# A change to a kernel

A Trainium2 kernel in raw Bass. Each change is traced through the code before it is run; then its result is given, and at the end why.

## The inputs

From the reference program:

~~~python
D_MODEL = 2048
BATCH = 1
SEQ = 512
DEPTH = 1
DEC_BATCH = 8
DEC_SEQ = 8
PAST_LEN = 1024
PAGE_SIZE = 128
HEAD_DIM = 128
ATTN_WIDTH = D_MODEL // 2
N_HEADS = ATTN_WIDTH // HEAD_DIM
LRU_WIDTH = D_MODEL - ATTN_WIDTH
LRU_BLOCKS = 8
LRU_BLOCK_W = LRU_WIDTH // LRU_BLOCKS
LRU_CONV_W = 4
LRU_C = 8.0
D_FF = 3 * D_MODEL
FFN_CONV_W = 3
Q_BLOCK = 128
N_MOD = 6
EPS = 1e-6
SB_SCALE = 1.0 / math.sqrt(HEAD_DIM)
SB_BIAS_INIT = -5.0
N_IN = 3 * ATTN_WIDTH + 2 * LRU_WIDTH
kernel_name = 'hymba_stickbreak_rglru_convffn_step'
~~~

The reference program's inputs, by name, type and shape:

~~~text
x_prompt: float32 [1, 512, 2048]
x_sample: float32 [8, 8, 2048]
c_prompt: float32 [1, 2048]
c_sample: float32 [8, 2048]
cache_k: float32 [1, 80, 128, 8, 128]
cache_v: float32 [1, 80, 128, 8, 128]
page_table: int32 [8, 8]
state_lru_conv: float32 [1, 8, 3, 1024]
state_lru_h: float32 [1, 8, 1024]
state_ffn_conv: float32 [1, 8, 2, 12288]
w_ada: float32 [1, 2048, 12288]
b_ada: float32 [1, 12288]
g_norm1: float32 [1, 2048]
w_in: float32 [1, 2048, 5120]
g_q: float32 [1, 128]
g_k: float32 [1, 128]
b_sb: float32 [1, 8]
w_lru_conv: float32 [1, 4, 1024]
b_lru_conv: float32 [1, 1024]
w_lru_a: float32 [1, 8, 128, 128]
b_lru_a: float32 [1, 8, 128]
w_lru_x: float32 [1, 8, 128, 128]
b_lru_x: float32 [1, 8, 128]
lru_lambda: float32 [1, 1024]
w_out: float32 [1, 2048, 2048]
g_norm2: float32 [1, 2048]
w_up: float32 [1, 2048, 12288]
w_ffn_conv: float32 [1, 3, 12288]
b_ffn_conv: float32 [1, 12288]
w_down: float32 [1, 6144, 2048]
~~~

## The kernel

This version passes the check below. Parts that the changes do not touch are left out, as marked.

~~~python
from contextlib import ExitStack
import concourse.bass as bass
from concourse import mybir
F32 = mybir.dt.float32
F32R = mybir.dt.float32r
I32 = mybir.dt.int32
ALU = mybir.AluOpType
ACT = mybir.ActivationFunctionType
P = 128
D = 2048
KT = D // P
SEQ = 512
NB = 8
NS = 8
SAMP = NB * NS
T = SEQ + SAMP
HALF = T // 2
# ... lines 18 to 20 left out
KB = 8
SLOTS = 4
NFF = 48
G = 6
NG = NFF // G
NM = 96
CB = 10
EPS = 1e-6
SCALE = float(P) ** -0.5
LRU_C = 8.0
V_BADA, V_G1, V_G2 = 0, 96, 112
V_LCW, V_LCB, V_BA, V_BX, V_LAM, V_GQ, V_GK = 128, 160, 168, 176, 184, 192, 193
V_FCW, V_FCB = 256, 544
# ... lines 34 to 39 stand in the diff
        eng.wait_ge(sem, value)
def turns(eng, n, body, straight=1):
    for i in range(straight):
        body(i)
    with eng.Fori(straight, n) as i:
        body(i)
def starts(i):
    return isinstance(i, int) and i == 0
def turn(base, i, per):
    return base + per * i, base // SLOTS + (per // SLOTS) * i
def ffn_up(g, j):
    return B_FFN + 40 * g + 4 * j, B_FFN // SLOTS + 10 * g + j
def ffn_down(g, m):
    return B_FFN + 40 * g + 24 + 4 * m, B_FFN // SLOTS + 10 * g + 6 + m
class Chain:
    def __init__(self, eng, sem):
        self.eng, self.sem, self.start, self.base, self.n = eng, sem, 0, 0, 0
    def enter(self, offset, per):
        self.base, self.per, self.n = offset + self.start, per, 0
# ... lines 59 to 62 left out
    def step(self, ins):
        ins.then_inc(self.sem, 1)
        self.n += 1
    def settle(self):
        self.eng.wait_ge(self.sem, self.base + self.n)
    def link(self, ins):
        self.step(ins)
        self.settle()
def build(nc, x_prompt, x_sample, c_prompt, c_sample, cache_k, cache_v, page_table,
# ... lines 72 to 78 left out
    ctx = ExitStack()
    temps = ExitStack()
    def sb(name, shape, dt=F32):
        return ctx.enter_context(nc.sbuf_tensor(name, shape, dt))
    def tmp(name, shape, dt=F32):
        return temps.enter_context(nc.sbuf_tensor(name, shape, dt))
    names = {}
    def sem(name):
        if name not in names:
            names[name] = ctx.enter_context(nc.semaphore(name))
# ... lines 89 to 96 stand in the diff
        w_lo = [sb(f"w_lo{s}", [P, KB, P], F32R) for s in range(SLOTS)]
        vec = sb("vec", [P, 640])
        mod = sb("mod", [P, NM, CB])
        ident = sb("ident", [P, P])
        neg_later = sb("neg_later", [P, P])
        neg_ones = sb("neg_ones", [P, P])
        before = sb("before", [P, P])
        cs = sb("cs", [P, KT, 2 * CB], F32R)
        eps = sb("eps", [P, 1])
        sel = sb("sel", [2 * CB, CB])
        mod_rows = sb("mod_rows", [2 * CB, 4, P])
        lst = sb("lst", [P, 256])
        lnew = sb("lnew", [P, 288])
        bias_h = sb("bias_h", [P, NH])
        c8 = sb("c8", [P, 2, NL])
        same = sb("same", [SAMP, SAMP])
# ... lines 113 to 123 left out
        qs = tmp("qs", [P, NH, SAMP])
        vs = tmp("vs", [SAMP, NH, P])
        zs = tmp("zs", [P, NH, SAMP])
# ... lines 127 to 139 left out
        ksn = tmp("ksn", [SAMP, P])
# ... lines 141 to 145 left out
        wself = tmp("wself", [SAMP, 512])
# ... lines 147 to 159 left out
        crl = tmp("crl", [P, 3 * P])
        mark2 = temps.pop_all()
        str_ = tmp("str_", [P, 12, P])
        sq2 = tmp("sq2", [P, 2, T])
        xres = tmp("xres", [P, 2, T])
        hp2 = tmp("hp2", [P, 2, SEQ])
        mt2 = tmp("mt2", [P, 2, 1024])
        rs2 = tmp("rs2", [P, T])
        s2 = tmp("s2", [P, KT, CB])
        t64 = tmp("t64", [P, 2, SAMP])
        temps.close()
# ... lines 171 to 179 stand in the diff
        temps.close()
# ... lines 181 to 186 stand in the diff
        up_s = [u[:, 2 + SEQ:].rearrange("p (b t) -> p b t", t=10) for u in up]
        s_raw = [sem(f"raw_loaded{s}") for s in range(SLOTS)]
        hi_done, lo_done, blk_used = sem("hi_done"), sem("lo_done"), sem("block_used")
        wi_v = w_in[0].rearrange("(k p) n -> p k n", p=P)
        wa_v = w_ada[0].rearrange("(k p) n -> p k n", p=P)
        wo_v = w_out[0].rearrange("(k p) n -> p k n", p=P)
        wu_v = w_up[0].rearrange("(k p) n -> p k n", p=P)
        wd_v = w_down[0].rearrange("(k p) n -> p k n", p=P)
        block = ctx.enter_context(nc.Block())
        @block.sync
        def _(sp):
            def load(u, k, view, row, nk, col):
                wait(sp, lo_done, u[0] + (k - SLOTS + 1))
                sp.dma_start(raw[k % SLOTS][:, 0:nk, :],
                             view[:, bass.ds(row, nk), bass.ds(col, P)]).then_inc(s_raw[k % SLOTS], 16)
            def tile(u, k, view, col):
                for h in range(2):
                    load(u, k + h, view, h * KB, KB, col)
# ... lines 205 to 234 left out
            sp.dma_start(xr[0:SAMP, 4, :], x_sample.rearrange("b t d -> (b t) d")).then_inc(x_loaded, 16)
# ... lines 236 to 247 left out
            def lru(i):
                u = turn(B_LRU, i, 16)
                for q in range(4):
                    load(u, 4 * q, wi_v, (q % 2) * KB, KB, 128 * i + (3072, 4096)[q // 2])
                    for r in range(3):
                        n = 3 * q + r
                        load(u, 4 * q + 1 + r, wa_v, (n % 2) * KB, KB, 768 * i + (40 + n // 2) * 128)
# ... lines 255 to 262 left out
            with sp.Fori(0, NG) as g:
                with sp.Fori(0, G) as j:
# ... lines 265 to 267 left out
                with sp.Fori(0, 4) as m:
                    u = ffn_down(g, m)
                    for c in range(4):
                        load(u, c, wd_v, G * g, G, 512 * m + 128 * c)
            for t in range(5):
# ... lines 273 to 275 left out
                sp.dma_start(dst, yr[0:P if t < 4 else SAMP, t % 2, :]).then_inc(sem(f"y_stored{t % 2}"), 16)
# ... lines 277 to 279 left out
        def _(pe):
            def ready(u, k):
                pe.wait_ge(lo_done, u[0] + (k + 1))
            def product(u, k, out, hi, lo, nk=KB, first=True, last=True, k0=0, each=None,
                        between=None):
                ready(u, k)
                s = k % SLOTS
                for kk in range(nk):
                    if between is not None:
                        between(kk)
                    if each is not None:
                        pe.wait_ge(each, k0 + kk + 1)
                    for w, xs in ((w_hi, (hi, lo)), (w_lo, (hi,))):
                        for x in xs:
                            for h in range(2):
                                mm = pe.matmul(out[:, h, :], w[s][:, kk, :], x[:, k0 + kk, h * HALF:(h + 1) * HALF],
                                               start=first and kk == 0 and w is w_hi and x is hi,
# ... lines 297 to 302 stand in the diff
                    for w in (w_hi, w_lo):
                        mm = pe.matmul(ps[0:2 * CB, 4, P * j:P * (j + 1)], cs[:, h * KB + kk, :], w[k % SLOTS][:, kk, :],
                                       start=h == 0 and kk == 0 and w is w_hi,
                                       stop=h == 1 and kk == KB - 1 and w is w_lo)
                mm.then_inc(blk_used, 1)
            def ada_chunk(u, k, j):
                for h in range(2):
                    ada_block(u, k + h, j, h)
            def turn_mod(n, t):
                pe.wait_ge(sem("rows_taken"), t + 1)
                for j in range(n):
# ... lines 314 to 318 left out
            for k in range(KT):
                mm = pe.transpose(ps[:, 0, CB * k:CB * k + CB], cflat[0:CB, D + k * P:D + (k + 1) * P], ident[0:CB, 0:CB])
# ... lines 321 to 323 left out
            for t in range(5):
                pe.transpose(ps[:, 1 + t // 4, (t % 4) * P:(t % 4 + 1) * P], vr[:, t, :], ident[:])
            for t in range(2):
                mm = pe.transpose(ps[:, 3, t * P:(t + 1) * P], lsr[:, t, :], ident[:])
# ... lines 328 to 332 left out
            def squares(k, first, last, ready_sem):
                pe.wait_ge(ready_sem, k + 1)
                for h in range(2):
                    mm = pe.matmul(ps[:, 1 + h, 0:HALF], neg_ones[:], sq[:, k % 2, h * HALF:(h + 1) * HALF],
                                   start=first, stop=last)
                mm.then_inc(sem("squares_used"), 1)
            for k in range(KT):
# ... lines 340 to 343 left out
                for t in range(4):
                    pe.transpose(ps[:, bp, t * P:(t + 1) * P], xr[:, t, k * P:(k + 1) * P], ident[:])
                pe.transpose(ps[:, bs, 0:SAMP], xr[0:SAMP, 4, k * P:(k + 1) * P], ident[0:SAMP, 0:SAMP]).then_inc(sem("x_turned"), 1)
# ... lines 347 to 349 left out
            for kk in (KT - 1,):
                pe.wait_ge(sem("x_taken_p"), kk + 1)
                pe.wait_ge(sem("x_taken_s"), kk + 1)
            def ada(i):
                u = turn(B_ADA, i, 8)
                wait(pe, sem("bank4_taken"), i)
# ... lines 356 to 359 left out
            def scores(i):
                pe.wait_ge(sem("qk_ready"), i)
                pe.wait_ge(sem("rk_taken"), i)
                wait(pe, sem("o_taken"), i - 1)
# ... lines 364 to 366 left out
                pe.matmul(ps[0:SAMP, 4, 384:384 + SAMP], kf[:, SEQ:T], qf[:, SEQ:T], start=True, stop=True) \
# ... lines 368 to 379 left out
            def turn_kv(i):
                for t in range(4):
                    pe.transpose(ps[:, 2, t * P:(t + 1) * P], vf[:, t * P:(t + 1) * P], ident[:])
                for t in range(4):
                    pe.transpose(ps[:, 3, t * P:(t + 1) * P], kf[:, t * P:(t + 1) * P], ident[:])
                pe.transpose(ps[0:SAMP, 4, 128:256], vf[:, SEQ:T], ident[:])
                pe.transpose(ps[0:SAMP, 4, 256:384], kf[:, SEQ:T], ident[:]).then_inc(sem("kv_turned"), 1)
# ... lines 387 to 393 left out
            def head_squares(b0, src, out_sem):
                for h in range(2):
                    mm = pe.matmul(ps[:, b0 + h, 0:HALF], neg_ones[:], src[:, h * HALF:(h + 1) * HALF],
                                   start=True, stop=True)
                mm.then_inc(out_sem, 1)
            def qkv(i):
                u = turn(B_QKV, i, 8)
                first = starts(i)
                wait(pe, sem("v_out"), i)
                each = sem("x1_ready") if first else None
                product(u, 0, gps[0], act_hi, act_lo, last=False, each=each)
                product(u, 1, gps[0], act_hi, act_lo, first=False, k0=KB, each=each)
                pe.wait_ge(sem("bank4_taken"), i + 8)
                ada_chunk(u, 2, 0)
                if not first:
                    scores(i)
                wait(pe, sem("rq_taken"), i)
                product(u, 4, gps[1], act_hi, act_lo, last=False)
# ... lines 412 to 438 left out
            def turn_k(i, h):
# ... lines 440 to 444 left out
                else:
                    wait(pe, sem("kb_taken"), 8 * i)
# ... lines 447 to 449 left out
            def score_k(i, h):
                s, a = h // 2, h % 2
                pe.wait_ge(sem("kb_taken" if a else "ka_taken"), 8 * i + s + 1)
                if h == 0:
                    wait(pe, sem("zc_taken"), i)
                for n in range(4):
                    c = s * 64 + (4 * a + n) * NS
                    mm = pe.matmul(ps[:, 7, c:c + NS], kt_[a][:, n, :], qs[:, 4 * a + n, bass.ds(8 * i, NS)],
                                   start=True, stop=True)
                mm.then_inc(sem("kb_used" if a else "ka_used"), 1)
            def page_sums(i):
                pe.wait_ge(sem("spc_ready"), i)
                wait(pe, sem("o2_taken"), i - 1)
                pe.matmul(ps[:, 6, :], neg_later[:], spc[:], start=True, stop=False)
                pe.matmul(ps[:, 6, :], neg_ones[:], suf[:], start=False, stop=True).then_inc(sem("sums2_mm"), 1)
            def weigh_page(i, s):
# ... lines 466 to 468 left out
                for h in range(NH):
                    mm = pe.matmul(ps[:, 6, h * NS:(h + 1) * NS], vpg[s % 2][:, h, :],
                                   suf[:, s * 64 + h * NS:s * 64 + (h + 1) * NS],
                                   start=s == 0 and h == 0, stop=False, skip_group_check=True)
                mm.then_inc(sem("v_used"), 1)
                if s == PAGES - 1:
                    for h in range(NH):
                        mm = pe.matmul(ps[:, 6, h * NS:(h + 1) * NS], vs[:, h, :],
                                       wself[:, bass.ds(8 * i + (h * SAMP - 8), NS)],
                                       start=False, stop=True, skip_group_check=True)
                    mm.then_inc(sem("o2_mm"), 1)
            def gate(i, which, out_sem):
                for h in range(2):
                    mm = pe.matmul(ps[:, h, 0:HALF], wg[:, which, :], xc[:, h * HALF:(h + 1) * HALF], start=True, stop=True)
                mm.then_inc(sem(out_sem), 1)
            def lru(i):
                u, prev = turn(B_LRU, i, 16), not starts(i)
                def between(q):
                    def f(kk):
                        t = 8 * q + kk
# ... lines 489 to 505 left out
                wait(pe, sem("i_taken"), i)
                for q in range(4):
                    if q == 2:
                        wait(pe, sem("gl_out"), i)
                    product(u, 4 * q, gps[q // 2], act_hi, act_lo, first=q % 2 == 0, last=q % 2 == 1, k0=KB * (q % 2),
# ... lines 511 to 525 left out
            def sum2(m, slot, first, last):
                pe.wait_ge(sem("sq2_ready"), m + 1)
                for h in range(2):
                    mm = pe.matmul(ps[:, 5 + h, 0:HALF], neg_ones[:], sq2[:, slot, h * HALF:(h + 1) * HALF],
                                   start=first, stop=last)
                mm.then_inc(sem("sq2_used"), 1)
            def out(i):
                u = turn(B_OUT, i, 12)
                first = isinstance(i, int)
                for j in range(4):
                    wait(pe, sem("x2_ready"), 4 * i + (j - 1))
                    if first and j == 0:
                        pe.wait_ge(sem("i_taken"), NL)
                    if first and j == 1:
                        pe.wait_ge(sem("gl_out"), NL)
                    k = (0, 2, 6, 8)[j]
                    each = sem("mix_ready") if first and j == 0 else None
                    product(u, k, gps[j % 2], act_hi, act_lo, last=False, each=each)
                    product(u, k + 1, gps[j % 2], act_hi, act_lo, first=False, k0=KB, each=each)
                    if j % 2:
                        if j == 1:
                            pe.wait_ge(sem("bank4_taken"), i + 33)
                        ada_chunk(u, k + 2, j // 2)
                    if not first or j:
                        sum2(4 * i + (j - 1), (j + 1) % 2, first and j == 1, False)
                turn_mod(2, i + 32)
            turns(pe, 4, out)
            sum2(KT - 1, 1, False, True)
            pe.wait_ge(sem("ffn_state_loaded"), 16)
            pe.wait_ge(sem("x2_ready"), KT)
            pe.wait_ge(sem("bank4_taken"), 37)
# ... lines 557 to 581 stand in the diff
                    for c in range(4):
                        if not isinstance(m, int) or m or c >= 2:
                            pe.wait_ge(sem("y_taken"), KT * g + 4 * m + c - 1)
                        product(u, c, gps[c % 2], g_hi, g_lo, nk=G)
                four(0)
                with pe.Fori(1, 4) as m:
                    four(m)
            up_tile(0, 0, each=sem("x3_ready"))
            with pe.Fori(1, G) as j:
                up_tile(0, j)
            down(0)
            with pe.Fori(1, NG) as g:
                with pe.Fori(0, G) as j:
# ... lines 595 to 597 left out
            pe.wait_ge(sem("cv_saved"), 4 * NFF)
            n = 0
            for t in range(5):
                w = P if t < 4 else SAMP
                for q in range(4):
                    if n >= 8:
                        pe.wait_ge(sem("y_odd" if n % 2 else "y_even"), (n - 8) // 2 + 1)
                    for k in range(4):
                        mm = pe.transpose(ps[0:w, n % 8, k * P:(k + 1) * P], X[:, 4 * q + k, t * P:t * P + w], ident[:])
# ... lines 607 to 609 left out
            for q in range(4):
                pe.wait_ge(sem("y_odd" if n % 2 else "y_even"), (n - 8) // 2 + 1)
                for k in range(4):
                    t = 4 * q + k
                    if t < 14:
                        w = min(P, 18 * NM - t * P)
                        mm = pe.transpose(ps[0:w, n % 8, k * P:(k + 1) * P], cvf[:, t * P:t * P + w], ident[:])
# ... lines 617 to 619 left out
        def _(act):
            ch = Chain(act, sem("act_steps"))
            def hi(u, k):
                s = k % SLOTS
                wait(act, blk_used, u[0] + (k - SLOTS + 1))
                act.wait_ge(s_raw[s], 16 * u[1] + 16 * (k // SLOTS + 1))
                act.activation(w_hi[s][:], raw[s][:], ACT.Copy).then_inc(hi_done, 1)
            def used(u, k):
                act.wait_ge(blk_used, u[0] + k)
# ... lines 629 to 632 left out
            act.activation(cs[:, :, 0:CB], ps[:, 0, 0:KT * CB].rearrange("p (k c) -> p k c", c=CB), ACT.Copy) \
               .then_inc(sem("c_hi"), 1)
            act.wait_ge(sem("vecs_turned"), 1)
            act.activation(vec[:, 0:512], ps[:, 1, :], ACT.Copy).then_inc(sem("vecs_taken"), 1)
            act.activation(vec[:, 512:640], ps[:, 2, 0:P], ACT.Copy).then_inc(sem("vecs_taken"), 1)
            u = turn(B_ADA, 0, 8)
            for k in range(SLOTS):
                hi(u, k)
            act.wait_ge(sem("c_taken"), 1)
            for k in range(KT):
                act.wait_ge(sem("x_turned"), k + 1)
                act.activation(X[:, k, 0:SEQ], ps[:, 5 + k % 2, :], ACT.Copy).then_inc(sem("x_taken_p"), 1)
# ... lines 645 to 651 left out
            ch.enter(0, 1)
            ch.link(act.activation(flat2(rs[:]), ps[:, 1:3, 0:HALF], ACT.Ln, bias=eps[:], scale=-1.0 / D))
            act.activation(rs[:], rs[:], ACT.Exp, scale=-0.5).then_inc(sem("rs_ready"), 1)
            ch.advance(1)
            def ada(i):
                u = turn(B_ADA, i, 8)
                for k in range(8):
                    hi(u, k + SLOTS)
            turns(act, 8, ada)
            for k in range(KT):
                act.wait_ge(sem("hp_ready"), k + 1)
                act.activation(act_hi[:, k, 0:SEQ], hp[k % 2], ACT.Identity, bias=mod[:, k, 8:9]).then_inc(sem("x1_hi"), 1)
                if k == 0:
                    act.wait_ge(sem("hs_ready"), 1)
                    act.activation(act_hi[:, :, SEQ:T], mod_t.rearrange("p (k n) -> p k n", n=SAMP), ACT.Copy) \
# ... lines 667 to 677 left out
            def take_v(i):
                act.wait_ge(sem("kv_turned"), i)
                wait(act, sem("o_mm"), i - 1)
                wait(act, sem("v_stored"), 16 * i - 16)
                act.activation(vn[:], ps[:, 2, :].rearrange("p (t d) -> p t d", d=P), ACT.Copy).then_inc(sem("vn_taken"), 1)
            def take_o(i):
                act.wait_ge(sem("o_mm"), i)
                act.activation(X[:, bass.ds(i - 1, 1), 0:SEQ].rearrange("p a n -> p (a n)"), ps[:, 7, :], ACT.Copy).then_inc(sem("o_taken"), 1)
            def qkv(i):
# ... lines 687 to 690 left out
                wait(act, sem("qk_ready"), i)
                act.activation(flat2(sqq[:]), gps[0], ACT.Square).then_inc(sem("q_out"), 1)
                act.activation(flat2(qraw[:]), gps[0], ACT.Copy).then_inc(sem("q_out"), 1)
# ... lines 694 to 702 left out
                act.activation(flat2(sqk[:]), gps[1], ACT.Square).then_inc(sem("k_out"), 1)
                act.activation(flat2(kraw[:]), gps[1], ACT.Copy).then_inc(sem("k_out"), 1)
# ... lines 705 to 711 left out
                act.activation(flat2(vf[:]), gps[0], ACT.Copy).then_inc(sem("v_out"), 1)
                if prev:
                    take_o(i)
                for src, b0, mm, rd, done in ((sqq, 2, "ssq_mm", "rq_taken", "rq_ready"),
# ... lines 716 to 720 left out
                    act.activation(src[:], src[:], ACT.Exp, scale=-0.5).then_inc(sem(done), 1)
# ... lines 722 to 737 left out
            act.activation(wself[:], spc[0:SAMP, :], ACT.Exp).then_inc(sem("self_w"), 1)
# ... lines 739 to 763 left out
            def take_o2(i):
                act.wait_ge(sem("o2_mm"), i)
                act.activation(X[:, 0:NH, bass.ds(NS * i + (SEQ - NS), NS)], ps[:, 6, 0:NH * NS].rearrange("p (h q) -> p h q", q=NS),
                               ACT.Copy).then_inc(sem("o2_taken"), 1)
            def take_keys(i, s):
                act.wait_ge(sem("ka_turned"), 8 * i + (s + 1))
                wait(act, sem("ka_used"), 8 * i + s)
                act.activation(kt_[0][:], ps[:, 5, :].rearrange("p (h k) -> p h k", k=P), ACT.Copy).then_inc(sem("ka_taken"), 1)
            def lru(i):
                u, prev = turn(B_LRU, i, 16), not starts(i)
                take_keys(i, 0)
                if prev:
                    ch.enter(2 * i - 2, 2)
# ... lines 777 to 790 left out
                wait(act, sem("lru_done"), i)
                act.activation(xlp[:, 3:3 + HALF], ps[:, 0, 0:HALF], ACT.Copy).then_inc(sem("xl_out"), 1)
                act.activation(xlp[:, 3 + HALF:3 + SEQ], ps[:, 1, 0:SEQ - HALF], ACT.Copy).then_inc(sem("xl_out"), 1)
                act.activation(xlp_s[:, :, 3:11], ps[:, 1, SEQ - HALF:HALF].rearrange("p (b t) -> p b t", t=NS), ACT.Copy) \
# ... lines 795 to 804 left out
                act.activation(flat2(La[:]), gps[0], ACT.Sigmoid, bias=vec[:, bass.ds(V_BA + i, 1)]).then_inc(sem("r_taken"), 1)
                hi(u, 16)
                used(u, 13)
                act.activation(flat2(gg[:]), gps[1], ACT.Gelu_apprx_tanh).then_inc(sem("gl_out"), 1)
# ... lines 809 to 811 left out
                act.activation(flat2(Lb[:]), gps[0], ACT.Sigmoid, bias=vec[:, bass.ds(V_BX + i, 1)]).then_inc(sem("i_taken"), 1)
# ... lines 813 to 816 left out
            ch.enter(0, 2)
# ... lines 818 to 824 left out
            act.wait_ge(blk_used, B_OUT)
            act.wait_ge(sem("o_taken"), NH)
            act.wait_ge(sem("o2_taken"), NL)
            for k in range(KT):
                if k == KT - 1:
                    act.wait_ge(sem("lru_done"), NL)
                act.activation(act_hi[:, k, :], X[:, k, :], ACT.Copy).then_inc(sem("mix_hi"), 1)
            def out(i):
                u = turn(B_OUT, i, 12)
                for j in range(4):
# ... lines 835 to 841 left out
                    wait(act, sem("sq2_used"), 4 * i + (j - 1))
# ... lines 843 to 846 left out
            act.activation(flat2(rs2[:]), ps[:, 5:7, 0:HALF], ACT.Ln, bias=eps[:], scale=-1.0 / D).then_inc(sem("rs2_taken"), 1)
            act.wait_ge(sem("rs2_taken"), 1)
            act.activation(rs2[:], rs2[:], ACT.Exp, scale=-0.5).then_inc(sem("rs2_ready"), 1)
            act.wait_ge(sem("ffn_state_turned"), 1)
            for q in range(3):
                act.activation(cv[:].rearrange("p r m -> p (r m)")[:, 2 * NM + 512 * q:2 * NM + 512 * (q + 1)],
                               ps[:, (7, 4, 3)[q], :], ACT.Copy).then_inc(sem("cv_taken"), 1)
            for k in range(KT):
                act.wait_ge(sem("hp2_ready"), k + 1)
                act.activation(act_hi[:, k, 0:SEQ], hp2[:, k % 2, :], ACT.Identity, bias=mod[:, 48 + k, 8:9]).then_inc(sem("x3_hi"), 1)
                if k == 0:
# ... lines 858 to 881 stand in the diff
                act.activation(g_hi[:, bass.ds(j, 1), :].rearrange("p a n -> p (a n)"), gp[:], ACT.Copy).then_inc(sem("g_hi_ready"), 1)
            def down(g, last):
                def four(m, end=False):
                    u = ffn_down(g, m)
                    if not end:
                        for c in range(4):
                            hi(u, c + 4)
                with act.Fori(0, 3) as m:
                    four(m)
                four(3, last)
            def group(g, last=False):
                if isinstance(g, int) and g == 0:
                    up_tile(0, 0)
                    with act.Fori(1, G) as j:
                        up_tile(0, j)
                else:
                    with act.Fori(0, G) as j:
                        up_tile(g, j)
                down(g, last)
# ... lines 901 to 904 left out
            for n in range(0, 24, 2):
                act.wait_ge(sem("y_turned"), n + 1)
                t, q = n // 4, n % 4
                w = P if t != 4 else SAMP
                if t < 5:
# ... lines 910 to 912 left out
                    act.activation(dst, ps[0:w, n % 8, :], ACT.Copy).then_inc(sem("y_even"), 1)
                else:
                    act.activation(crt[:, 4 * q:4 * q + 4, :], ps[:, n % 8, :].rearrange("p (a b) -> p a b", b=P), ACT.Copy).then_inc(sem("y_even"), 1)
        @block.vector
        def _(dve):
            ch = Chain(dve, sem("dve_steps"))
            def lo(u, k):
                s = k % SLOTS
                dve.wait_ge(hi_done, u[0] + (k + 1))
                dve.tensor_tensor(w_lo[s][:], raw[s][:], w_hi[s][:].bitcast(F32), ALU.subtract).then_inc(lo_done, 1)
            def take_rows(u, blocks, n):
                dve.wait_ge(blk_used, u[0] + blocks)
                dve.tensor_copy(mod_rows[:, 0:n, :], ps[0:2 * CB, 4, 0:P * n].rearrange("p (a b) -> p a b", b=P)) \
                   .then_inc(sem("rows_taken"), 1)
            def take_mod(n, m0, t, done=True):
                dve.wait_ge(sem("mod_turned"), t + 1)
                ins = dve.tensor_tensor(mod[:, bass.ds(m0, n), :], ps[:, 4, 448:448 + CB * n].rearrange("p (n c) -> p n c", c=CB),
                                        vec[:, bass.ds(m0, n)].unsqueeze(2).to_broadcast([P, n, CB]), ALU.add)
                if done:
# ... lines 932 to 937 left out
            dve.tensor_copy(lst[:], ps[:, 3, 0:256]).then_inc(sem("vecs_taken"), 1)
            u = turn(B_ADA, 0, 8)
            for k in range(SLOTS):
                lo(u, k)
            for k in range(KT):
                dve.wait_ge(sem("x_turned"), k + 1)
                dve.tensor_copy(X[:, k, SEQ:T], ps[:, (7, 3)[k % 2], 0:SAMP]).then_inc(sem("x_taken_s"), 1)
# ... lines 945 to 947 left out
            def ada(i):
                u = turn(B_ADA, i, 8)
                for k in range(8):
                    lo(u, k + SLOTS)
# ... lines 952 to 954 left out
            def modulate(s_, t_, v_, rstd, m_scale, m_shift, v_g, hs_sem):
                k4 = [P, KT, NB, NS]
                ch.link(dve.scalar_tensor_tensor(s_, mod[:, m_scale:m_scale + KT, :], 1.0,
                                                 vec[:, v_g:v_g + KT].unsqueeze(2).to_broadcast([P, KT, CB]), ALU.add, ALU.mult))
                ch.link(dve.tensor_tensor(v_.rearrange("p (k n) -> p k n", n=SAMP), X[:, :, SEQ:T],
                                          rstd[:, SEQ:T].unsqueeze(1).to_broadcast([P, KT, SAMP]), ALU.mult))
                t4 = t_.rearrange("p (k b t) -> p k b t", b=NB, t=NS)
                ch.link(dve.tensor_tensor(t4, v_.rearrange("p (k b t) -> p k b t", b=NB, t=NS),
                                          s_[:, :, 0:NB].unsqueeze(3).to_broadcast(k4), ALU.mult))
                dve.tensor_tensor(t4, t4, mod[:, m_shift:m_shift + KT, 0:NB].unsqueeze(3).to_broadcast(k4), ALU.add) \
                   .then_inc(hs_sem, 1)
            def modulated(s_, t_, halves, rstd, m_shift, names4):
                hp_ready, hi_sem, hi_s, ready = (sem(n) for n in names4)
                def scaled(k):
                    if k >= 2:
                        dve.wait_ge(ready, k - 1)
# ... lines 971 to 973 left out
                for k in range(KT):
                    if k + 1 < KT:
                        scaled(k + 1)
                    if k == 0:
                        dve.wait_ge(hi_s, 1)
                        dve.tensor_tensor(act_lo[:, :, SEQ:T], t_.rearrange("p (k n) -> p k n", n=SAMP),
                                          act_hi[:, :, SEQ:T].bitcast(F32), ALU.subtract)
                    dve.wait_ge(hi_sem, k + 1)
                    dve.scalar_tensor_tensor(act_lo[:, k, 0:SEQ], halves[k % 2], mod[:, m_shift + k, 8:9],
                                             act_hi[:, k, 0:SEQ].bitcast(F32), ALU.add, ALU.subtract).then_inc(ready, 1)
            dve.wait_ge(sem("rs_ready"), 1)
            dve.wait_ge(sem("bank4_taken"), 8)
            ch.enter(0, 3)
# ... lines 987 to 990 left out
            def softplus(i):
# ... lines 992 to 998 left out
                dve.scalar_tensor_tensor(sp_[:], zf[:], 0.0, wt[:], ALU.max, ALU.add).then_inc(sem("sp_whole"), 1)
# ... lines 1000 to 1002 left out
                for j in J0:
                    ins = dve.tensor_tensor(sp_[:, j:j + P], sp_[:, j:j + P], before[:], ALU.mult)
                ins.then_inc(sem("sp_ready"), 1)
            def log_weights(i):
                dve.wait_ge(sem("sums_mm"), i)
                dve.wait_ge(sem("sp_ready"), i)
                for b, j0, n in ((5, 0, 512), (6, 512, 384), (7, 896, 384)):
                    ins = dve.tensor_tensor(zf[:, j0:j0 + n], ps[:, b, 0:n], zf[:, j0:j0 + n], ALU.add)
                ins.then_inc(sem("arg_ready"), 1)
                dve.wait_ge(sem("w_exp"), i)
                for j in J0:
                    ins = dve.tensor_tensor(wt[:, j:j + P], wt[:, j:j + P], before[:], ALU.mult)
# ... lines 1015 to 1020 left out
            def take_sample(i):
# ... lines 1022 to 1027 left out
                dve.tensor_copy(zs[0:SAMP, h, :].rearrange("p a d -> p (a d)"), b4[:, 384:448]).then_inc(sem("bank4_taken"), 1)
# ... lines 1029 to 1073 left out
            dve.scalar_tensor_tensor(z3, z3, SCALE, bias_h[0:SAMP, :].unsqueeze(2).to_broadcast([SAMP, NH, SAMP]),
                                     ALU.mult, ALU.add).then_inc(sem("self_z"), 1)
# ... lines 1076 to 1083 left out
            dve.tensor_tensor(spc[0:SAMP, :], ps[0:SAMP, 7, :], spc[0:SAMP, :], ALU.add).then_inc(sem("self_arg"), 1)
# ... lines 1085 to 1095 left out
            def recurrence_a(i):
                dve.wait_ge(sem("a_ready"), 2 * i)
                ch.link(dve.tensor_tensor(La[:], Lc[:], Lc[:], ALU.mult))
                dve.scalar_tensor_tensor(xd, La[:], 1.0, xd, ALU.add, ALU.mult).then_inc(sem("m2_ready"), 1)
# ... lines 1100 to 1121 left out
            def take_keys(i, s):
                dve.wait_ge(sem("kb_turned"), 8 * i + (s + 1))
                wait(dve, sem("kb_used"), 8 * i + s)
                dve.tensor_copy(kt_[1][:], ps[:, 5, :].rearrange("p (h k) -> p h k", k=P)).then_inc(sem("kb_taken"), 1)
            def take_scores(i):
                dve.wait_ge(sem("ka_used"), 8 * i)
                dve.wait_ge(sem("kb_used"), 8 * i)
                for s in range(PAGES):
                    c = slice(s * 64, (s + 1) * 64)
                    ins = dve.scalar_tensor_tensor(zc[:, c].rearrange("p (h q) -> p h q", q=NS),
# ... lines 1132 to 1134 left out
            def softplus_pages(i):
# ... lines 1136 to 1139 left out
                wait(dve, sem("o2_mm"), i - 1)
                ch.link(dve.tensor_copy(suf[:, 448:512].rearrange("p (h q) -> p h q", q=NS), zs[:, :, bass.ds(NS * i - NS, NS)]))
                for s in range(6, -1, -1):
                    ins = dve.tensor_tensor(suf[:, s * 64:(s + 1) * 64], suf[:, (s + 1) * 64:(s + 2) * 64],
# ... lines 1144 to 1148 left out
            def page_args(i):
                dve.wait_ge(sem("sums2_mm"), i)
                dve.tensor_tensor(zc[:], ps[:, 6, :], zc[:], ALU.add).then_inc(sem("argc_ready"), 1)
# ... lines 1152 to 1155 left out
            def tap(i, w):
                xc_s = xc[:, SEQ:T].rearrange("p (b t) -> p b t", t=NS)
                col = vec[:, bass.ds(V_LCW + w * NL + i, 1)]
                if w == 3:
                    bcol = vec[:, bass.ds(V_LCB + i, 1)]
                    ch.step(dve.tensor_scalar(xc[:, 0:SEQ], xlp[:, w:w + SEQ], col, bcol, ALU.mult, ALU.add))
                    ch.link(dve.tensor_scalar(xc_s, xlp_s[:, :, w:w + NS], col, bcol, ALU.mult, ALU.add))
                else:
                    ch.step(dve.scalar_tensor_tensor(xc[:, 0:SEQ], xlp[:, w:w + SEQ], col, xc[:, 0:SEQ], ALU.mult, ALU.add))
                    ins = dve.scalar_tensor_tensor(xc_s, xlp_s[:, :, w:w + NS], col, xc_s, ALU.mult, ALU.add)
# ... lines 1166 to 1170 left out
            def lru(i):
                u, prev = turn(B_LRU, i, 16), not starts(i)
                ch.enter((PS + CS) * i - PS, PS + CS) if prev else ch.enter(0, CS)
# ... lines 1174 to 1211 left out
            ch.enter(0, PS)
# ... lines 1213 to 1221 left out
            for k in range(KT):
                dve.wait_ge(sem("mix_hi"), k + 1)
                dve.tensor_tensor(act_lo[:, k, :], X[:, k, :], act_hi[:, k, :].bitcast(F32), ALU.subtract) \
                   .then_inc(sem("mix_ready"), 1)
            def gated(m, bank, gate, gate_s, base, base_s, t, done):
                tile_ = X[:, bass.ds(m, 1), :].rearrange("p a n -> p (a n)")
                dve.tensor_tensor(t, ps[:, bank + 1, SEQ - HALF:HALF].rearrange("p (b t) -> p b t", t=NS),
                                  gate_s.to_broadcast([P, NB, NS]), ALU.mult).then_inc(sem("gated_part"), 1)
                dve.scalar_tensor_tensor(tile_[:, 0:HALF], ps[:, bank, 0:HALF], gate, base[:, 0:HALF], ALU.mult, ALU.add)
                dve.scalar_tensor_tensor(tile_[:, HALF:SEQ], ps[:, bank + 1, 0:SEQ - HALF], gate, base[:, HALF:SEQ],
                                         ALU.mult, ALU.add)
                return dve.tensor_tensor, (tile_[:, SEQ:T].rearrange("p (b t) -> p b t", t=NS), t, base_s, ALU.add)
            def out(i):
                u = turn(B_OUT, i, 12)
                for j in range(4):
# ... lines 1237 to 1242 left out
                    dve.wait_ge(blk_used, u[0] + (k + 2))
# ... lines 1244 to 1248 left out
                    f, a = gated(m, 2 * (j % 2), gt[:, 8:9], gt[:, 0:NB].unsqueeze(2), base,
                                 base[:, SEQ:T].rearrange("p (b t) -> p b t", t=NS),
                                 t64[:, j % 2, :].rearrange("p (b t) -> p b t", t=NS), None)
                    dve.wait_ge(sem("gated_part"), 4 * i + (j + 1))
                    f(*a).then_inc(sem("x2_ready"), 1)
                take_rows(u, 12, 2)
                take_mod(2, 88 + 2 * i, 32 + i)
            turns(dve, 4, out)
            dve.wait_ge(sem("rs2_ready"), 1)
            dve.wait_ge(sem("x2_ready"), KT)
            dve.wait_ge(sem("bank4_taken"), 37)
            dve.wait_ge(blk_used, B_FFN)
            ch.enter(0, 3)
            modulate(s2[:], mt2[:, 0, :], mt2[:, 1, :], rs2, 64, 48, V_G2, sem("hs2_ready"))
            ch.leave()
# ... lines 1264 to 1277 stand in the diff
                for w in (2, 1, 0):
                    col = vec[:, bass.ds(m + (V_FCW + w * NM), 1)]
                    if w == 2:
                        bcol = vec[:, bass.ds(m + V_FCB, 1)]
                        ch.step(dve.tensor_scalar(uc[which][:, 0:SEQ], up[which][:, w:w + SEQ], col, bcol, ALU.mult, ALU.add))
                        ch.link(dve.tensor_scalar(uc_s, up_s[which][:, :, w:w + NS], col, bcol, ALU.mult, ALU.add))
                    else:
                        ch.step(dve.scalar_tensor_tensor(uc[which][:, 0:SEQ], up[which][:, w:w + SEQ], col,
                                                         uc[which][:, 0:SEQ], ALU.mult, ALU.add))
                        ins = dve.scalar_tensor_tensor(uc_s, up_s[which][:, :, w:w + NS], col, uc_s, ALU.mult, ALU.add)
                        if w:
                            ch.link(ins)
                        else:
# ... lines 1291 to 1297 stand in the diff
                lo(u, 6)
                lo(u, 7)
                convolve(1, nt, sem("value_out"), sem("value_conv"))
                dve.wait_ge(sem("value_conv"), nt + 1)
                dve.wait_ge(sem("gelu_done"), nt + 1)
                dve.tensor_tensor(gp[:], uc[0][:], uc[1][:], ALU.mult).then_inc(sem("gp_ready"), 1)
                dve.wait_ge(sem("gp_ready"), nt + 1)
                dve.wait_ge(sem("g_hi_ready"), nt + 1)
                h = bass.ds(j, 1)
                dve.tensor_tensor(g_lo[:, h, :].rearrange("p a n -> p (a n)"), gp[:],
                                  g_hi[:, h, :].rearrange("p a n -> p (a n)").bitcast(F32), ALU.subtract).then_inc(sem("g_ready"), 1)
                ch.leave()
            def down(g, last):
                def four(m, end=False):
                    u = ffn_down(g, m)
                    for c in range(4):
                        if not end:
# ... lines 1315 to 1317 left out
                        dve.wait_ge(blk_used, u[0] + (c + 1))
                        wait(dve, sem("y_taken"), tiles)
                        tile_ = X[:, bass.ds(mm, 1), :].rearrange("p a n -> p (a n)")
                        gt = mod[:, bass.ds(mm + 80, 1), :].rearrange("p a c -> p (a c)")
                        ts_ = tile_[:, SEQ:T].rearrange("p (b t) -> p b t", t=NS)
                        f, a = gated(mm, 2 * (c % 2), gt[:, 8:9], gt[:, 0:NB].unsqueeze(2), tile_, ts_,
                                     t64b[:, c % 2, :].rearrange("p (b t) -> p b t", t=NS), None)
# ... lines 1325 to 1329 left out
                four(3, last)
            def group(g, last=False):
                if isinstance(g, int) and g == 0:
                    up_tile(0, 0)
                    with dve.Fori(1, G) as j:
                        up_tile(0, j)
                else:
                    with dve.Fori(0, G) as j:
                        up_tile(g, j)
                down(g, last)
# ... lines 1340 to 1343 left out
            for n in range(1, 24, 2):
                dve.wait_ge(sem("y_turned"), n + 1)
                t, q = n // 4, n % 4
                w = P if t != 4 else SAMP
# ... lines 1348 to 1357 left out
        def _(pool):
            def hold(name, value):
                wait(pool, sem(name), value)
# ... lines 1361 to 1366 left out
            pool.memset(ident[:], 0.0)
# ... lines 1368 to 1371 left out
            pool.affine_select(out=ident[:], in_=ident[:], compare_op=ALU.not_equal, fill=1.0, base=0,
# ... lines 1373 to 1384 left out
            same3 = same[:].rearrange("p (b t) -> p b t", t=NS)
            pool.affine_select(out=same3, in_=same3, compare_op=ALU.is_gt, fill=0.0, base=0,
                               pattern=[[NS, NB], [1, NS]], channel_multiplier=-1).then_inc(sem("filled"), 1)
            pool.wait_ge(sem("filled"), 2)
            pool.affine_select(out=same3, in_=same3, compare_op=ALU.is_ge, fill=0.0, base=0,
                               pattern=[[-NS, NB], [0, NS]], channel_multiplier=1).then_inc(sem("consts"), 1)
# ... lines 1391 to 1393 left out
            pool.memset(zs[SAMP:P], 0.0).then_inc(sem("zs_zeroed"), 1)
# ... lines 1395 to 1491 left out
            pool.wait_ge(sem("lnew_taken"), 2)
# ... lines 1493 to 1495 left out
            pool.dma_start(cl, crl[0:24, 0:P]).then_inc(stored, 16)
            pool.dma_start(cls[0:104], crl[24:128, 0:P]).then_inc(stored, 16)
            pool.dma_start(cls[104:192], crl[0:88, P:2 * P]).then_inc(stored, 16)
            pool.dma_start(lru_h_prompt.rearrange("a b (r c) -> (a b r) c", c=P), crl[88:96, P:2 * P]).then_inc(stored, 16)
            pool.dma_start(hs[0:32], crl[96:128, P:2 * P]).then_inc(stored, 16)
            pool.dma_start(hs[32:64], crl[0:32, 2 * P:3 * P]).then_inc(stored, 16)
            pool.wait_ge(stored, 96)
            def save(which, nt, conv_sem, out_sem):
                pool.wait_ge(conv_sem, nt + 1)
                m = bass.ds(nt + NFF * which, 1)
                pool.tensor_copy(cv[:, 0:2, m], up[which][:, SEQ:SEQ + 2].unsqueeze(2)).then_inc(sem("cv_saved"), 1)
                pool.tensor_copy(cv[:, 2:18, m].rearrange("p (b w) c -> p b (w c)", w=2), up_s[which][:, :, 8:10]).then_inc(sem("cv_saved"), 1)
            def states(nt):
                save(0, nt, sem("gate_conv"), None)
                save(1, nt, sem("value_conv"), None)
# ... lines 1511 to 1545 left out
~~~

## The check

Each version is built for the chip and then run in the instruction-level simulator with its race detector on. The run must end, and the outputs must be finite and agree with the reference within bounds. A version can fail by a data race, a semaphore race, a deadlock, NaN or inf, wrong values, a read of memory that it has not written, or a refusal by the build. The simulator fills memory that was never written with NaN and refuses most reads of bytes that still belong to an earlier tile.

## Change 1, to the kernel above

~~~diff
--- before.py
+++ after.py
@@ -34,6 +34,8 @@
 B_ADA, B_QKV, B_LRU, B_OUT, B_FFN = 0, 64, 128, 256, 304
 J0 = (0, 512, 896, 1152)
 QW = (512, 384, 256, 128)
+W3 = 2 * T // 3
+W6 = T // 3
 ZB = ((5, 0), (6, 0), (7, 0), (7, 256))
 def wait(eng, sem, value):
     if not isinstance(value, int) or value > 0:
@@ -89,8 +91,8 @@
         return names[name]
     x_save = nc.dram_tensor("x_save", (P, KT * T), F32, kind="Internal").ap()
     with ctx:
-        act_hi = sb("act_hi", [P, KT, T], F32R)
-        act_lo = sb("act_lo", [P, KT, T], F32R)
+        act2 = sb("act2", [P, KT, 2, T], F32R)
+        act_hi, act_lo = act2[:, :, 0, :], act2[:, :, 1, :]
         X = sb("X", [P, KT, T])
         raw = [sb(f"raw{s}", [P, KB, P]) for s in range(SLOTS)]
         w_hi = [sb(f"w_hi{s}", [P, KB, P], F32R) for s in range(SLOTS)]
@@ -171,9 +173,10 @@
         g_hi = tmp("g_hi", [P, G, T], F32R)
         g_lo = tmp("g_lo", [P, G, T], F32R)
         up = [tmp(f"up{i}", [P, 2 + SEQ + NB * 10]) for i in range(2)]
+        part = tmp("part", [P, T])
         uc = [tmp(f"uc{i}", [P, T]) for i in range(2)]
         gp = tmp("gp", [P, T])
-        t64b = tmp("t64b", [P, 2, SAMP])
+        t64b = lst[:, 0:2 * SAMP].rearrange("p (s n) -> p s n", n=SAMP)
         temps.close()
         yr = tmp("yr", [P, 2, D])
         crt = tmp("crt", [P, 14, P])
@@ -181,6 +184,7 @@
         mark2.close()
         ps = ctx.enter_context(nc.psum_tensor("ps", [P, 8, 512], F32))
         gps = [ps[:, 0:2, 0:HALF], ps[:, 2:4, 0:HALF]]
+        ups = [ps[:, 0:3, 0:W3], ps[:, 3:6, 0:W3]]
         def flat2(a):
             return a.rearrange("p (h n) -> p h n", h=2)
         xlp_s = xlp[:, 3 + SEQ:].rearrange("p (b t) -> p b t", t=11)
@@ -297,6 +301,22 @@
                                                stop=last and kk == nk - 1 and w is w_lo)
                 mm.then_inc(blk_used, 1)
                 return mm
+            def product3(u, k, out, first=True, last=True, k0=0, each=None):
+                ready(u, k)
+                s = k % SLOTS
+                for kk in range(KB):
+                    if each is not None:
+                        pe.wait_ge(each, k0 + kk + 1)
+                    begin, end = first and kk == 0, last and kk == KB - 1
+                    both = act2[:, k0 + kk, :, :].rearrange("p a t -> p (a t)")
+                    for n in range(3):
+                        pe.matmul(out[:, n, :], w_hi[s][:, kk, :], both[:, n * W3:(n + 1) * W3],
+                                  start=begin, stop=end)
+                    pe.matmul(out[:, 0, 0:HALF], w_lo[s][:, kk, :], both[:, 0:HALF], start=False, stop=end,
+                              skip_group_check=True)
+                    mm = pe.matmul(out[:, 2, W3 - HALF:W3], w_lo[s][:, kk, :], both[:, HALF:T], start=False, stop=end,
+                                   skip_group_check=True)
+                mm.then_inc(blk_used, 1)
             def ada_block(u, k, j, h):
                 ready(u, k)
                 for kk in range(KB):
@@ -557,25 +577,26 @@
             for t in range(12):
                 mm = pe.transpose(ps[:, (7, 4, 3)[t // 4], (t % 4) * P:(t % 4 + 1) * P], str_[:, t, :], ident[:])
             mm.then_inc(sem("ffn_state_turned"), 1)
+            pe.wait_ge(sem("rs2_taken"), 1)
             for t, n in ((0, P), (1, P), (2, 32)):
-                mm = pe.transpose(ps[0:n, 2, t * P:(t + 1) * P], lnew[:, t * P:t * P + n], ident[:])
+                mm = pe.transpose(ps[0:n, 6, t * P:(t + 1) * P], lnew[:, t * P:t * P + n], ident[:])
             mm.then_inc(sem("lnew_turned"), 1)
             def up_tile(g, j, each=None):
                 u, nt = ffn_up(g, j), G * g + j
-                wait(pe, sem("gate_out"), 3 * nt)
+                wait(pe, sem("gate_out"), 2 * nt)
                 if not isinstance(g, int) or g:
                     pe.wait_ge(sem("y_taken"), KT * g)
-                product(u, 0, gps[0], act_hi, act_lo, last=False, each=each)
-                product(u, 1, gps[0], act_hi, act_lo, first=False, k0=KB, each=each)
+                product3(u, 0, ups[0], last=False, each=each)
+                product3(u, 1, ups[0], first=False, k0=KB, each=each)
                 if each is not None:
                     pe.wait_ge(sem("cv_taken"), 3)
                     pe.wait_ge(sem("lnew_taken"), 2)
-                wait(pe, sem("value_out"), 3 * nt)
-                product(u, 2, gps[1], act_hi, act_lo, last=False)
-                product(u, 3, gps[1], act_hi, act_lo, first=False, k0=KB)
+                wait(pe, sem("value_out"), 2 * nt)
+                product3(u, 2, ups[1], last=False)
+                product3(u, 3, ups[1], first=False, k0=KB)
             def down(g):
-                pe.wait_ge(sem("gate_out"), 3 * G * g + 3 * G)
-                pe.wait_ge(sem("value_out"), 3 * G * g + 3 * G)
+                pe.wait_ge(sem("gate_out"), 2 * G * g + 2 * G)
+                pe.wait_ge(sem("value_out"), 2 * G * g + 2 * G)
                 pe.wait_ge(sem("g_ready"), G * g + G)
                 def four(m):
                     u = ffn_down(g, m)
@@ -858,24 +879,24 @@
                     act.wait_ge(sem("hs2_ready"), 1)
                     act.activation(act_hi[:, :, SEQ:T], mt2[:, 0, :].rearrange("p (k n) -> p k n", n=SAMP), ACT.Copy) \
                        .then_inc(sem("x3_hi_s"), 1)
-            def take_up(u, which, nt, done):
-                wait(act, sem("cv_saved"), 4 * nt)
-                wait(act, sem("g_ready"), nt)
-                b0 = 2 * which
-                act.activation(up[which][:, 2:2 + HALF], ps[:, b0, 0:HALF], ACT.Copy).then_inc(done, 1)
-                act.activation(up[which][:, 2 + HALF:2 + SEQ], ps[:, b0 + 1, 0:SEQ - HALF], ACT.Copy).then_inc(done, 1)
-                act.activation(up_s[which][:, :, 2:10], ps[:, b0 + 1, SEQ - HALF:HALF].rearrange("p (b t) -> p b t", t=NS),
-                               ACT.Copy).then_inc(done, 1)
+            def take_part(which, nt, done):
+                wait(act, done, 2 * nt)
+                if which:
+                    act.wait_ge(sem("gate_out"), 2 * nt + 2)
+                else:
+                    wait(act, sem("value_out"), 2 * nt)
+                act.activation(part[:, 0:W6], ups[which][:, 1, W6:W3], ACT.Copy).then_inc(sem("part_taken"), 1)
+                act.activation(part[:, W6:T], ups[which][:, 2, :], ACT.Copy).then_inc(sem("part_taken"), 1)
             def up_tile(g, j):
                 u, nt = ffn_up(g, j), G * g + j
                 hi(u, 4)
                 hi(u, 5)
                 used(u, 2)
-                take_up(u, 0, nt, sem("gate_out"))
+                take_part(0, nt, sem("gate_out"))
                 hi(u, 6)
                 hi(u, 7)
                 used(u, 4)
-                take_up(u, 1, nt, sem("value_out"))
+                take_part(1, nt, sem("value_out"))
                 act.wait_ge(sem("gate_conv"), nt + 1)
                 act.activation(uc[0][:], uc[0][:], ACT.Gelu_apprx_tanh).then_inc(sem("gelu_done"), 1)
                 act.wait_ge(sem("gp_ready"), nt + 1)
@@ -1264,14 +1285,21 @@
             ch.advance(3)
             modulated(s2, mt2[:, 0, :], [hp2[:, 0, :], hp2[:, 1, :]], rs2, 48, ("hp2_ready", "x3_hi", "x3_hi_s", "x3_ready"))
             dve.wait_ge(sem("lnew_turned"), 1)
-            dve.tensor_copy(crl[:, 0:256], ps[:, 2, 0:256]).then_inc(sem("lnew_taken"), 1)
-            dve.tensor_copy(crl[0:32, 256:384], ps[0:32, 2, 256:384]).then_inc(sem("lnew_taken"), 1)
+            dve.tensor_copy(crl[:, 0:256], ps[:, 6, 0:256]).then_inc(sem("lnew_taken"), 1)
+            dve.tensor_copy(crl[0:32, 256:384], ps[0:32, 6, 256:384]).then_inc(sem("lnew_taken"), 1)
             dve.wait_ge(sem("x3_ready"), KT)
             for w in range(2):
                 dve.memset(up[w][:, 0:2], 0.0)
             dve.wait_ge(sem("cv_taken"), 3)
             def convolve(which, nt, out_sem, done):
-                dve.wait_ge(out_sem, 3 * nt + 3)
+                dve.wait_ge(sem("part_taken"), 4 * nt + 2 * which + 2)
+                wait(dve, sem("cv_saved"), 4 * nt)
+                pu = ups[which]
+                ch.step(dve.tensor_tensor(up[which][:, 2:2 + W3], pu[:, 0, :], part[:, 0:W3], ALU.add))
+                dve.tensor_tensor(up[which][:, 2 + W3:2 + SEQ], pu[:, 1, 0:SEQ - W3], part[:, W3:SEQ], ALU.add).then_inc(out_sem, 1)
+                dve.tensor_tensor(up_s[which][:, :, 2:10], pu[:, 1, SEQ - W3:W6].rearrange("p (b t) -> p b t", t=NS),
+                                  part[:, SEQ:T].rearrange("p (b t) -> p b t", t=NS), ALU.add).then_inc(out_sem, 1)
+                dve.wait_ge(out_sem, 2 * nt + 2)
                 m = nt + NFF * which
                 ch.link(dve.tensor_copy(up_s[which][:, :, 0:2], cv[:, 2:18, bass.ds(m, 1)].rearrange("p (b w) c -> p b (w c)", w=2)))
                 uc_s = uc[which][:, SEQ:T].rearrange("p (b t) -> p b t", t=NS)
@@ -1291,7 +1319,7 @@
                             ins.then_inc(done, 1)
             def up_tile(g, j):
                 u, nt = ffn_up(g, j), G * g + j
-                ch.enter(12 * nt, 12)
+                ch.enter(14 * nt, 14)
                 lo(u, 4)
                 lo(u, 5)
                 convolve(0, nt, sem("gate_out"), sem("gate_conv"))
~~~

### Trace

1. Diff in order.
- Adds W3 = 384 and W6 = 192 (T = 576, HALF = 288).
- `act_hi` and `act_lo` become views of `act2` [P,16,2,576].
- Adds `part` [P,576]; `t64b` becomes a view of `lst`.
- Adds `ups`, PSUM banks 0-2 and 3-5.
- Adds `product3`, five matmuls per kk.
- PE: waits `rs2_taken`; the lnew transposes move from bank 2 to bank 6; gate_out and value_out counts go from 3 to 2 per tile.
- ACT: `take_up` becomes `take_part`, with new semaphore `part_taken`.
- DVE: crl is copied from bank 6; `convolve` gains three adds and waits; the chain goes from 12 to 14 per tile.

2. Layout of `act2`. For one k, "p a t -> p (a t)" is 1152 contiguous columns: hi 0..575, lo 576..1151. `act_hi[:, k, 0:SEQ]` is then a unit-stride run, and `act_hi[:, :, SEQ:T]` steps by 1152 along the same partition. Dim 0 still supplies the partitions. The two old tensors and `act2` both take 73728 bytes. Every printed use indexes or bitcasts a view, which stays well formed.

3. Do the columns of `product3` meet? With w_hi, bank 0 gets hi 0..383. Bank 1 gets hi 384..575 in columns 0..191 and lo 0..191 in 192..383. Bank 2 gets lo 192..575. With w_lo, hi 0..287 goes to bank 0 columns 0..287. Hi 288..575 goes to bank 2 columns 96..383, which hold lo 288..575. DVE adds bank 0 to part 0..383 and bank 1 columns 0..191 to part 384..575. Part 0..191 comes from bank 1 columns 192..383, and part 192..575 from bank 2. Column 100 gets hi·w_hi and hi·w_lo from bank 0 and lo·w_hi from part. Column 300 gets hi·w_hi from bank 0 and the other two from bank 2. Column 500 gets hi·w_hi from bank 1 and the rest from bank 2. Each output holds the three terms once.

4. Accumulation bits. At kk 0 of the first product each bank has a start=True matmul over 384 columns, before any w_lo matmul into it. The Trainium skill (PSUM) says a first_mm clears the bank's bits in the written quadrants and sets those of its own columns. The w_lo matmuls land inside those columns and add. The second product has first=False, so nothing clears. At the last kk w_lo follows a stop=True, but last_mm has no effect on hardware by the same page and both calls carry skip_group_check. Each output stays in one bank.

5. Banks on the first tile. Could `ups[0]` overwrite live data? Banks 0-3 held `out` results; PE waits x2_ready 16. Bank 2 no longer takes lnew. Banks 3 and 4 hold state transposes, and `cv_taken` 3 precedes the value product. Banks 5 and 6 held the square sums: ACT's Ln increments rs2_taken, which PE awaits before writing bank 6 and long before bank 5. PE issued sum2(15) before that wait, so ACT can reach Ln. DVE reads bank 6 after lnew_turned.

6. Can two engines meet in a gate bank? ACT reads banks 1 and 2 after `used(u, 2)`. DVE waits part_taken 4nt + 2, which is 2 at nt=0, 94 at nt=23 and 190 at nt=47, before reading 0 and 1. For value it waits 4nt + 4, ending at 192 = 4·48. PE writes 3-5 during gate evacuation. Its next gate product waits gate_out 2(nt+1), incremented after DVE saw both ACT reads.

7. The bank-0 add increments only the chain, not gate_out. Is PE free to overwrite bank 0 early? The increments of gate_out sit on the two later VectorE adds. The Trainium skill says the VectorE queue is strict FIFO (PSUM) and that the next op does not start until the pipe empties (VectorE drain). The bank-0 PSUM reads have therefore ended before the last counted add completes. That closes a read before PE's overwrite, and says nothing yet of the data written to `up`.

8. For the written data: the adds write `up`; the DVE then waits out_sem 2nt + 2, covering the counted two. The halo copy `ch.link` then settles at base + 2, which includes the first add's step. Only afterwards do the taps read `up`. Visibility is closed by semaphores.

9. Chain count per convolve: one add, one halo link, two for w=2, two for w=1, one step for w=0, so 7. Twice is 14, matching `ch.enter(14 * nt, 14)`.

10. Reuse of `part`. ACT's value write waits gate_out 2nt + 2; its next gate write waits value_out 2(nt + 1). The counted adds follow the first, so all DVE reads are over. All 576 columns are written before each read.

11. Waits that left with `take_up`. `cv_saved` 4nt moves to DVE, now the writer of `up`, and closes Pool's reads. `g_ready` nt is gone: ACT's later g_hi write still waits gp_ready nt + 1, which DVE issues after the previous g_lo subtract. In-place Gelu waits gate_conv nt + 1. PE's reads of g_hi in the previous group precede `used(u, 2)`.

12. Deadlock? In tile nt ACT needs blk_used u+2, then DVE needs part_taken, then ACT's hi(6) needs blk_used u+3, whose product uses preloaded block 2 and waits value_out 2nt. ACT's value part needs gate_out 2nt + 2, which DVE gives before lo(6). DVE's `cv_saved` 4nt needs Pool's saves of tile nt-1, triggered by value_conv nt. No circle. `down(g)` wants 12g + 12, the count after six tiles.

13. Memory overlays. With the printed sizes the preceding phase ends at 31104 bytes above the common base (str_ to t64). By the sizes alone, the new phase has up1 end at about 32400, part at about 34704 and gp at about 41616, against about 39824 for the old end with t64b. `part` lies above everything of the preceding phase. Growth is 1792 bytes; the total depends on left-out allocations and cannot be formed. `up` still covers rs2 and s2, whose last DVE reads precede the DVE writes, and ACT's exp on rs2 came before rs2_ready.

14. `t64b` in `lst`: 128 of 256 columns, loaded for the LRU state. The printed output state comes from `lnew` and `crl`. DVE writes `t64b` in `down`, after lru_done was awaited on ACT and the whole `out` phase. The LRU readers themselves are left out.

15. Operand legality: the adds take one PSUM and one SBUF input and write fp32 SBUF; the ACT copies read PSUM. Views [P,8,8] cover 64 columns at bank 1 columns 128..191 and part 512..575, both the sample columns.

16. No printed line yields a fault. The riskiest new access is the DVE read of bank 0 without a gate_out increment, closed by the later adds on the same queue together with the wait at 2nt; next is the space growth, which printed lines cannot total. The forecast is that the version passes.

Verdict before the run: it passes the check (chance of passing: 83 in 100).

### Result

The version passed the check. It also gave the right result on a Trainium2 chip.

## Why change 1 passed

A near version failed with a data race:

~~~text
PsumBankConflict: PSUM bank conflict (core 0): DVE READ(ps) and the earlier PE WRITE(ps) both use PSUM bank 2, partitions 0-31, and nothing orders them: the earlier instruction is PE instruction #10714 and engine DVE is only synchronized with PE instructions through #10639.
Prior Instruction I-5690 :  PE Matmult out=[dt.float32@ps_set+1120:[[4096, 128], [1, 288]]] in=[dt.float32r@act2_set+16416:[[18432, 128], [1, 288]], dt.float32r@w_lo1_set+768:[[1024, 128], [1, 128]]] start_tensor_calc=False stop_tensor_calc=False tile_size=(128, 128) tile_position=(0, 0) 
[cut]
~~~

From that version to this one:

~~~diff
--- before.py
+++ after.py
@@ -312,5 +312,5 @@
                     for n in range(3):
                         pe.matmul(out[:, n, :], w_hi[s][:, kk, :], both[:, n * W3:(n + 1) * W3],
-                                  start=begin, stop=end and n == 1)
+                                  start=begin, stop=end)
                     pe.matmul(out[:, 0, 0:HALF], w_lo[s][:, kk, :], both[:, 0:HALF], start=False, stop=end,
                               skip_group_check=True)
@@ -578,6 +578,7 @@
                 mm = pe.transpose(ps[:, (7, 4, 3)[t // 4], (t % 4) * P:(t % 4 + 1) * P], str_[:, t, :], ident[:])
             mm.then_inc(sem("ffn_state_turned"), 1)
+            pe.wait_ge(sem("rs2_taken"), 1)
             for t, n in ((0, P), (1, P), (2, 32)):
-                mm = pe.transpose(ps[0:n, 2, t * P:(t + 1) * P], lnew[:, t * P:t * P + n], ident[:])
+                mm = pe.transpose(ps[0:n, 6, t * P:(t + 1) * P], lnew[:, t * P:t * P + n], ident[:])
             mm.then_inc(sem("lnew_turned"), 1)
             def up_tile(g, j, each=None):
@@ -1285,6 +1286,6 @@
             modulated(s2, mt2[:, 0, :], [hp2[:, 0, :], hp2[:, 1, :]], rs2, 48, ("hp2_ready", "x3_hi", "x3_hi_s", "x3_ready"))
             dve.wait_ge(sem("lnew_turned"), 1)
-            dve.tensor_copy(crl[:, 0:256], ps[:, 2, 0:256]).then_inc(sem("lnew_taken"), 1)
-            dve.tensor_copy(crl[0:32, 256:384], ps[0:32, 2, 256:384]).then_inc(sem("lnew_taken"), 1)
+            dve.tensor_copy(crl[:, 0:256], ps[:, 6, 0:256]).then_inc(sem("lnew_taken"), 1)
+            dve.tensor_copy(crl[0:32, 256:384], ps[0:32, 6, 256:384]).then_inc(sem("lnew_taken"), 1)
             dve.wait_ge(sem("x3_ready"), KT)
             for w in range(2):
~~~

The easiest place to break was the first gate product. Formerly it wrote `gps[0]`, banks 0 and 1. `product3` with `ups[0]` also writes bank 2, while `pe.wait_ge(sem("lnew_taken"), 2)` still stands after both gate products. The unchanged kernel could turn `lnew` in bank 2, because only the value product wrote that bank and it came after the wait.

The near version kept `ps[0:n, 2, ...]` and had DVE copy from bank 2. Its message names a DVE read and a PE write at offset 1120 = 2·512 + 96, with `w_lo1` at 768 = 6·128 and `act2` at 16416 = 14·1152 + 288. That is `product3(u, 1, ups[0], ...)`, kk 6, the `w_lo` matmul into columns 96 to 383. The DVE read is likely a `crl` copy; the message does not name it.

This version turns `lnew` into bank 6, outside `ups` (banks 0 to 5). `pe.wait_ge(sem("rs2_taken"), 1)` keeps the transposes behind ACT's `Ln` read of banks 5 and 6, and `lnew_turned` orders the DVE copies. The deciding rule is in the message and the Trainium skill's PSUM page: engines sharing a bank and quadrant must be ordered, whatever the columns. The pass was also seen on a chip.

The trace in hindsight. The forecast was right. Step 5 decided it: bank 2 "no longer takes lnew", and `rs2_taken` guards bank 6. It did not spell out that `lnew_taken` is awaited only after the gate products, which is why bank 2 would fail.

Step 7 is false in "the next op does not start until the pipe empties": the VectorE page adds that a next op that is not held starts earlier, and these adds all start at quadrant 0 in each memory. What remains is the strict FIFO queue, an order the checker accepted.

Recounted and correct: 14 chain steps, `part_taken` 94 and 190, the end 31104, growth 1792. The pass settles the space doubt of step 13 and the `lst` reuse of step 14, which rested on left-out readers.

To carry over. When a product's output grows to another PSUM bank, list what still occupies that bank and check that the wait for its last reader stands before the first product, not merely before a later one.
